# A change to a kernel

A Trainium2 kernel in raw Bass. Each change is traced through the code before it is run; then its result is given, and at the end why.

## The inputs

From the reference program:

~~~python
D_MODEL = 1024
BATCH = 1
SEQ = 512
DEPTH = 1
DEC_BATCH = 8
DEC_SEQ = 16
PAST_LEN = 256
CHUNK = 64
Q_BLOCK = 128
EPS = 1e-6
FOX_HEADS = 8
FOX_HEAD_DIM = 64
FOX_WIDTH = FOX_HEADS * FOX_HEAD_DIM
FORGET_BIAS_INIT = 2.0
MLA_HEADS = 8
MLA_NOPE_DIM = 64
MLA_ROPE_DIM = 32
MLA_V_DIM = 64
MLA_Q_LORA = 256
MLA_KV_LORA = 128
MLA_WIDTH = MLA_HEADS * MLA_V_DIM
ROPE_BASE = 10000.0
MIX_WIDTH = FOX_WIDTH + MLA_WIDTH
OFF_FQ = 0
OFF_FK = OFF_FQ + FOX_WIDTH
OFF_FV = OFF_FK + FOX_WIDTH
OFF_FF = OFF_FV + FOX_WIDTH
OFF_CQ = OFF_FF + FOX_HEADS
OFF_CKV = OFF_CQ + MLA_Q_LORA
OFF_KR = OFF_CKV + MLA_KV_LORA
IN_WIDTH = OFF_KR + MLA_ROPE_DIM
PEER_HEADS = 8
PEER_N_KEYS = 128
PEER_EXPERTS = PEER_N_KEYS * PEER_N_KEYS
PEER_KEY_DIM = 256
PEER_HALF = PEER_KEY_DIM // 2
PEER_TOPK = 16
PEER_TOK_BLOCK = 128
kernel_name = "fox_mla_peer_streaming_step"
F32 = jnp.float32
_drawn_inputs = setup_inputs
def setup_inputs(seed: int = 0) -> dict:
    key = jax.random.key(seed)
    ks = jax.random.split(key, 24)
    n = jax.random.normal
    D = D_MODEL
    return {
        "x_prompt": n(ks[0], (BATCH, SEQ, D), F32),
        "x_sample": n(ks[1], (DEC_BATCH, DEC_SEQ, D), F32),
        "cache_fox_k": n(ks[2], (DEPTH, DEC_BATCH, PAST_LEN, FOX_HEADS, FOX_HEAD_DIM), F32),
        "cache_fox_v": n(ks[3], (DEPTH, DEC_BATCH, PAST_LEN, FOX_HEADS, FOX_HEAD_DIM), F32),
        "cache_fox_logf": jax.nn.log_sigmoid(FORGET_BIAS_INIT + n(ks[4], (DEPTH, DEC_BATCH, PAST_LEN, FOX_HEADS), F32)),
        "cache_mla_ckv": n(ks[5], (DEPTH, DEC_BATCH, PAST_LEN, MLA_KV_LORA), F32),
        "cache_mla_krope": n(ks[6], (DEPTH, DEC_BATCH, PAST_LEN, MLA_ROPE_DIM), F32),
        "g_mix": 1.0 + 0.02 * n(ks[7], (DEPTH, D), F32),
        "w_in": n(ks[8], (DEPTH, D, IN_WIDTH), F32) * D ** -0.5,
        "b_f": FORGET_BIAS_INIT + 0.1 * n(ks[9], (DEPTH, FOX_HEADS), F32),
        "g_q": 1.0 + 0.02 * n(ks[10], (DEPTH, MLA_Q_LORA), F32),
        "w_uq": n(ks[11], (DEPTH, MLA_Q_LORA, MLA_HEADS * (MLA_NOPE_DIM + MLA_ROPE_DIM)), F32) * MLA_Q_LORA ** -0.5,
        "g_kv": 1.0 + 0.02 * n(ks[12], (DEPTH, MLA_KV_LORA), F32),
        "w_ukv": n(ks[13], (DEPTH, MLA_KV_LORA, MLA_HEADS * (MLA_NOPE_DIM + MLA_V_DIM)), F32) * MLA_KV_LORA ** -0.5,
        "w_o": n(ks[14], (DEPTH, MIX_WIDTH, D), F32) * MIX_WIDTH ** -0.5,
        "g_ffn": 1.0 + 0.02 * n(ks[15], (DEPTH, D), F32),
        "w_pq": n(ks[16], (DEPTH, D, PEER_HEADS * PEER_KEY_DIM), F32) * D ** -0.5,
        "peer_sub_keys": n(ks[17], (DEPTH, 2, PEER_HEADS, PEER_N_KEYS, PEER_HALF), F32) * PEER_HALF ** -0.5,
        "peer_u": n(ks[18], (DEPTH, PEER_EXPERTS, D), F32) * D ** -0.5,
        "peer_v": n(ks[19], (DEPTH, PEER_EXPERTS, D), F32) * PEER_HEADS ** -0.5,
        "g_final": 1.0 + 0.02 * n(ks[20], (D,), F32),
    }
def setup_inputs(seed=0):
    import zlib
    import numpy as np
    out = dict(_drawn_inputs(seed))
    spreads = {}
    factors = {'g_mix': 2.823, 'g_q': 6.605, 'g_kv': 3.053, 'g_final': 8.645, 'g_ffn': 5.769}
    for name, (base, spread) in spreads.items():
        noise = np.random.default_rng([zlib.crc32(name.encode()), seed]).standard_normal(out[name].shape)
        drawn = base * np.exp(spread * noise) if base else spread * noise
        out[name] = __import__('jax').numpy.asarray(drawn.astype(out[name].dtype))
    for name, factor in factors.items():
        out[name] = (out[name] * factor).astype(out[name].dtype)
    return out
~~~

## The kernel

This version passes the check below. Parts that the changes do not touch are left out, as marked.

~~~python
from contextlib import ExitStack
import numpy as np
import concourse.bass as bass
from concourse import mybir
F32 = mybir.dt.float32
F32R = mybir.dt.float32r
BF16 = mybir.dt.bfloat16
U32 = mybir.dt.uint32
ALU = mybir.AluOpType
ACT = mybir.ActivationFunctionType
AX = mybir.AxisListType
P = 128
D = 1024
KD = D // P
SEQ, DB, DS, PAST = 512, 8, 16, 256
TP = SEQ // P
T = TP + 1
NT = T * P
FH, HD = 8, 64
MH, NOPE, ROPE, VD = 8, 64, 32, 64
QL, KVL = 256, 128
L = PAST + DS
# ... lines 23 to 25 left out
MLA_SCALE = float(NOPE + ROPE) ** -0.5
PH, NK, TK = 8, 128, 16
# ... lines 28 to 31 left out
NEG = -1e30
GROUP = 2
TD = 3
NTD = TD * P
# ... lines 36 to 45 left out
PARTS = 4
PART = CHUNK // PARTS
LAST_ORDER = [*range(TD, T), *range(TD)]
def peer_step_kernel(nc, t_in, t_out):
    base, end = 16512, 229344
    class Region:
        def __init__(self, at):
            self.at = at
        def __call__(self, name, shape, dtype=F32):
# ... lines 55 to 57 left out
            assert self.at <= end, (name, self.at)
            return t
    with ExitStack() as ctx:
        def sem(name):
            return ctx.enter_context(nc.semaphore(name))
        r = Region(base)
        ident = r("ident", [P, P])
# ... lines 65 to 70 stand in the diff
        selh = r("selh", [P, FH, P], BF16)
        selb = r("selb", [P, DB, P])
        cb = r("cb", [P, 3 * P + DS], BF16)
        gm = r("gm", [P, KD])
        bfb = r("bfb", [P, T, FH])
        gq = r("gq", [P, QL])
        gkv = r("gkv", [P, KVL])
        fv = r("fv", [P, T, FH * HD])
        zt_at = r.at
        zT = r("zT", [P, T, 4, P])
        fqT = r("fqT", [P, 4, NT])
        kt_at = r.at
        kT = r("kT", [P, 4, NT])
        ncT = r("ncT", [P, SEQ])
        nc3 = r("nc3", [P, SEQ], BF16)
        nc_mid = r("nc_mid", [P, SEQ], BF16)
        w_uv = r("w_uv", [P, MH * VD])
        wu_at = r.at
        w_uq = r("w_uq", [P, 2, MH, P])
# ... lines 90 to 100 left out
        qps = z("qps", [P, DB, MH, DS])
        qrs = z("qrs", [P, DB, MH, DS])
# ... lines 103 to 113 left out
        assert wv_at + 4 * KD * FH * HD <= wk_at
        sq = Region(a1.at)("sq", [P, KD, NT])
# ... lines 116 to 121 left out
        h_lo = Region(a_at)("h_lo", [P, KD, NT], F32R)
# ... lines 123 to 125 left out
        wq_lo = Region(wq_at)("wq_lo", [P, KD, FH * HD], F32R)
        h_hi2 = [Region(at)(f"h_hi{n}", [P, KD // 2, NT], F32R) for n, at in enumerate((zt_at, kt_at))]
        def h_hi(k):
            return h_hi2[k // (KD // 2)][:, k % (KD // 2)]
        a2 = Region(a_at)
# ... lines 131 to 139 stand in the diff
        vs = s1("vs", [P, 2, 2, FH * HD])
        ckTs = s1("ckTs", [P, 2, L])
        krTs = s1("krTs", [P, 2, L])
        assert s1.at <= zr_at
        s2 = Region(r2_at)
        kTs = s2("kTs", [P, 2, 4, L])
        vn = s2("vn", [P, 2, FH * HD])
        ckr = s2("ckr", [P, 2, 2, KVL])
        ckn = s2("ckn", [P, 2, KVL])
        lfs = s2("lfs", [P, L])
        ncS = s2("ncS", [P, L])
        assert s2.at <= a_at
# ... lines 152 to 175 left out
        hh = hd("hh", [P, KD, NTD], F32R)
# ... lines 177 to 236 left out
        spill = nc.dram_tensor("gate_matrix", [CHUNKS, P, NK, CHUNK], F32, kind="Internal").ap()
        ps = ctx.enter_context(nc.psum_tensor("ps", [P, 8, 512], F32))
# ... lines 239 to 249 left out
        nc_ready, ncs_ready, lfs_loaded = sem("nc_ready"), sem("ncs_ready"), sem("lfs_loaded")
        mq_done, mq_nope, mq_rope = sem("mq_done"), sem("mq_nope"), sem("mq_rope")
        mk_done, mk_copied, kr_copied = sem("mk_done"), sem("mk_copied"), sem("kr_copied")
        qp_done, qs_ready, qbd_ready = sem("qp_done"), sem("qs_ready"), sem("qbd_ready")
        s_done, max_ready, exp_done, p_ready = sem("s_done"), sem("max_ready"), sem("exp_done"), sem("p_ready")
# ... lines 255 to 261 stand in the diff
            sem(n) for n in ("out_done", "x2_ready", "ss2_ready", "rt2_ready", "h2_ready"))
        h2t_done, h2t_copied = sem("h2t_done"), sem("h2t_copied")
        pq_done, pq_copied, sc_done, sc_copied, sc_read = (
            sem(n) for n in ("pq_done", "pq_copied", "sc_done", "sc_copied", "sc_read"))
# ... lines 266 to 283 left out
        dots_done, gelu_done, wts_ready, half_done, acc_done = (
            sem(n) for n in ("dots_done", "gelu_done", "wts_ready", "half_done", "acc_done"))
        ss3_ready, rt4_ready, y_ready, y_stored = (
            sem(n) for n in ("ss3_ready", "rt4_ready", "y_ready", "y_stored"))
# ... lines 288 to 311 stand in the diff
        block = ctx.enter_context(nc.Block())
        @block.sync
        def _(sp):
            ld = sp.dma_start
            ld(ones[:], t_in["ones"]).then_inc(first_loaded, 16)
            ld(gm[:], t_in["gm"]).then_inc(first_loaded, 16)
            for n in range(2):
                k = slice(n * KD // 2, (n + 1) * KD // 2)
                ld(hT[:, k], t_in["xT"][:, k]).then_inc(x_loaded[n], 16)
            ld(wr[:], t_in["wr"]).then_inc(wr_loaded, 16)
            for dst, name in ((ident, "ident"), (c_rope, "c_rope"), (c_rrow, "c_rrow"),
                              (cb, "cb"), (bfb, "bfb"), (gq, "gq"), (gkv, "gkv")):
                ld(dst[:], t_in[name]).then_inc(c_loaded, 16)
            ld(selh[0:96], t_in["selh"]).then_inc(c_loaded, 16)
            ld(selb[0:DB * FH], t_in["selb"]).then_inc(c_loaded, 16)
# ... lines 327 to 330 left out
            sp.wait_ge(meansq, 1)
# ... lines 332 to 335 left out
            rows = lambda name: t_out[name].rearrange("(t p) c -> p t c", p=P)
# ... lines 337 to 341 left out
            ld(rows("krope"), krl[:, :, 64:64 + ROPE]).then_inc(state_stored, 16)
            sp.wait_ge(state_stored, 16 * 5)
            sp.wait_ge(tr_copied, 10)
            ld(lfs[0:64, 0:PAST], t_in["past_logf"]).then_inc(lfs_loaded, 16)
            new_logf = t_out["logf"][SEQ:NT].rearrange("(b q) h -> b h q", b=DB)
            for b in range(DB):
                ld(lfs[b * FH:(b + 1) * FH, PAST:L], new_logf[b], allow_slow_non_contiguous=True).then_inc(lfs_loaded, 16)
            def load_batch(b):
                s = b % 2
                if b == 0:
                    sp.wait_ge(qs_ready, 3)
                    sp.wait_ge(mk_copied, 8)
                if b >= 2:
                    sp.wait_ge(pv_done, batch_read(b - 2))
                q = batch_loaded[s]
                new = slice(SEQ + b * DS, SEQ + (b + 1) * DS)
                ld(kTs[:, s, :, 0:PAST], t_in["past_k"][b]).then_inc(q, 16)
                ld(vs[:, s], t_in["past_v"][b].rearrange("(j p) c -> p j c", p=P)).then_inc(q, 16)
                ld(vn[0:DS, s], t_out["fv"][new]).then_inc(q, 16)
                ld(ckTs[:, s, 0:PAST], t_in["past_ckvT"][b]).then_inc(q, 16)
# ... lines 362 to 371 stand in the diff
            sp.wait_ge(o_copied, 8)
            sp.wait_ge(lat_copied, 1)
            ld(x2[:], t_in["xr"].rearrange("(t p) c -> p t c", p=P)).then_inc(late_loaded, 16)
            ld(gffn[:], t_in["gffn"]).then_inc(late_loaded, 16)
            ld(gfin[:], t_in["gfin"]).then_inc(late_loaded, 16)
            ld(iota[:], t_in["iota"]).then_inc(late_loaded, 16)
            for h in range(PH):
                if h >= 2:
                    sp.wait_ge(pq_done, h - 1)
                ld(wpq[:, h % 2], t_in["wpq"][h]).then_inc(wpq_loaded[h % 2], 16)
                if h == 1:
                    sp.wait_ge(out_done, T)
# ... lines 384 to 387 left out
            sp.wait_ge(eidx_ready, 1)
            load_u(slice(0, 1), 0)
            sp.sem_inc(stage_free, 2)
# ... lines 391 to 399 left out
            with sp.Fori(0, TG) as t:
                with sp.Fori(0, GI) as j:
# ... lines 402 to 407 left out
                    for step in range(STEPS):
                        n, s = i * STEPS + step, step % PER
                        sp.wait_ge(a_done, n + 1)
                        load_u(bass.ds((n + 1) % BLOCKS, 1), (s + 1) % PER)
                        sp.wait_ge(av_done, n + 1)
                        ld(vb[:, s], t_in["peer_v"][bass.ds(n * P, P), :]).then_inc(vb_loaded[s], 16)
            sp.wait_ge(ub_loaded[0], 16 * (BLOCKS // PER + 1))
            for u, t in enumerate(LAST_ORDER):
                sp.wait_ge(y_ready, u + 1)
                ld(t_out["y"][t * P:(t + 1) * P], yout[:, t]).then_inc(y_stored, 16)
            sp.wait_ge(y_stored, 16 * T)
        @block.gpsimd
        def _(pool):
            links = [0]
            def link(ins):
                links[0] += 1
                ins.then_inc(pool_chain, 1)
                pool.wait_ge(pool_chain, links[0])
            pool.wait_ge(tr_copied, 5)
            pool.wait_ge(proj_done, 23)
            for h in range(MH):
# ... lines 429 to 440 stand in the diff
                s = b % 2
                new = slice(b * DS, (b + 1) * DS)
                if b == 0:
                    pool.wait_ge(state_stored, 16 * 5)
                    pool.wait_ge(qs_ready, 3)
                    pool.wait_ge(mk_copied, 8)
                    pool.wait_ge(tr_copied, 10)
                if b >= 2:
                    pool.wait_ge(pv_done, batch_read(b - 2))
                for i, (dst, src) in enumerate(((kTs[:, s, :, PAST:L], kT[:, :, SEQ + b * DS:SEQ + (b + 1) * DS]),
                                                (ckTs[:, s, PAST:L], zT[:, TP, 2, new]),
                                                (krTs[64:96, s, PAST:L], zT[64:96, TP, 3, new]))):
                    nc.gpsimd.tensor_copy(dst, src).then_inc(new_keys, 1)
                    pool.wait_ge(new_keys, 3 * b + i + 1)
# ... lines 455 to 460 left out
            def decode(pair, parts):
# ... lines 462 to 467 left out
                for c, oh, dst in parts:
# ... lines 469 to 475 left out
                    for s in range(2):
                        ins = nc.gpsimd.tensor_tensor(dst[:, :, bass.ds((pair * 2 + s) * TK, TK)],
# ... lines 478 to 507 left out
        def _(act):
            links = [0]
            A = nc.scalar.activation
            def link(ins):
                links[0] += 1
                ins.then_inc(act_chain, 1)
                act.wait_ge(act_chain, links[0])
# ... lines 515 to 557 left out
            for u in range(10):
                act.wait_ge(tr_done, u + 1)
                bank = ps[:, 6 + u % 2].rearrange("p (c k) -> p c k", c=4)
# ... lines 561 to 564 left out
            for h in range(MH):
                b = 3 * (h % 2)
                act.wait_ge(mq_done, h + 1)
                A(qmT[0:NOPE, h, 0:SEQ], ps[0:NOPE, b], ACT.Copy, scale=MLA_SCALE)
                A(qmT[0:NOPE, h, SEQ:NT], ps[0:NOPE, b + 2, 0:P], ACT.Copy, scale=MLA_SCALE).then_inc(mq_nope, 1)
            for u in range(12):
                act.wait_ge(mk_done, u + 1)
                bank = ps[:, u % 4]
                if u < 8:
                    A(kmT[0:NOPE, u], bank[0:NOPE], ACT.Copy).then_inc(mk_copied, 1)
                else:
                    A(vm[:, u - 8], bank, ACT.Copy).then_inc(mk_copied, 1)
            for g in range(2):
# ... lines 578 to 580 left out
                A(qps[:, :, 4 * g:4 * g + 4, :].rearrange("p b h q -> p h b q"),
                  ps[:, 4 + g].rearrange("p (h b q) -> p h b q", h=4, b=DB), ACT.Copy).then_inc(qs_ready, 1)
            act.wait_ge(mq_rope, MH)
            A(qrs[64:96].rearrange("p b h q -> p h b q"),
# ... lines 585 to 606 stand in the diff
                if n_ >= 2:
                    copy_transposed(n_ - 2)
            for t in range(T):
                act.wait_ge(ss2_ready, t + 1)
                A(small[:, 45 + t:46 + t], small[:, 40 + t:41 + t], ACT.Sqrt, scale=1.0 / D,
                  bias=eps_col[:, 0:1]).then_inc(rt2_ready, 1)
                if t == T - 1:
                    act.wait_ge(h2t_copied, 2 * t)
                    A(hh[:], h2T[:, :, 0:NTD], ACT.Copy).then_inc(hh_ready, 1)
                for g in range(2):
                    act.wait_ge(h2t_done, 2 * t + g + 1)
                    A(h2T[:, 4 * g:4 * g + 4, t * P:(t + 1) * P],
                      ps[:, 4 + g].rearrange("p (c k) -> p c k", c=4), ACT.Copy).then_inc(h2t_copied, 1)
            def copy_queries(h):
# ... lines 621 to 624 left out
                A(pq[:, s, :, 0:SEQ], ps[:, 0:2, :], ACT.Copy)
# ... lines 626 to 645 left out
            def scale_two(quarter):
                act.wait_ge(asel_ones, quarter + 1)
                for k in range(PART - 2, PART):
                    tok = quarter * PART + k
                    ins = A(asel[:, quarter % PARTS, k], asel[:, quarter % PARTS, k], ACT.Copy, scale=gT[:, tok:tok + 1])
# ... lines 651 to 668 left out
            with act.Fori(0, TG) as t:
                with act.Fori(0, GI) as j:
                    i = t * GI + j
                    for step in range(STEPS):
# ... lines 673 to 676 left out
                        A(vh[:, s % 2], vb[:, s], ACT.Copy).then_inc(vh_ready, 1)
                        act.wait_ge(ub_loaded[nxt], 16 * turn + (32 if nxt == 0 else 16))
                        act.wait_ge(a_done, n + 3)
                        A(uh[:, nxt % 2], ub[:, nxt], ACT.Copy).then_inc(uh_ready, 1)
# ... lines 681 to 685 left out
                        A(acth[:, s % 2], actv[:, s % 2], ACT.Copy).then_inc(acth_ready, 1)
            for u, t in enumerate(LAST_ORDER[:TG]):
                act.wait_ge(ss3_ready, u + 1)
                A(small[:, 45 + t:46 + t], small[:, 40 + t:41 + t], ACT.Sqrt, scale=1.0 / D,
                  bias=eps_col[:, 0:1]).then_inc(rt4_ready, 1)
            for t in range(TD):
                act.wait_ge(dense_done, t + 1)
                link(A(yout[:, t], ps[:, 2 * t:2 * t + 2].rearrange("p a b -> p (a b)"), ACT.Square,
                       accum_out=small[:, 40 + t:41 + t]))
                A(small[:, 45 + t:46 + t], small[:, 40 + t:41 + t], ACT.Sqrt, scale=1.0 / D,
                  bias=eps_col[:, 0:1]).then_inc(rt4_ready, 1)
# ... lines 697 to 703 stand in the diff
                mm(ps[:, 0, :], ones[:], sq[:, k, 0:SEQ], start=(k == 0), stop=(k == KD - 1))
                last = mm(ps[:, 1, 0:P], ones[:], sq[:, k, SEQ:NT], start=(k == 0), stop=(k == KD - 1))
            last.then_inc(meansq, 1)
            for n in range(23):
                if n >= 4:
                    pe.wait_ge(proj_copied, n - 3)
                bank = ps[:, 2 + n % 4]
                if n in (0, 5, 10, 15):
                    pe.wait_ge(w_split, n // 5 + 1)
                for k in range(KD):
                    if n == 0:
                        pe.wait_ge(h_split, k + 1)
                    if n < 15:
                        rows = slice(n % 5 * P, (n % 5 + 1) * P)
                        w_hi, w_lo = ((wr_hi, wr_lo), (wk_hi, wk_lo), (wv_hi, wv_lo))[n // 5]
                        out = bank[:, 0:w_hi.shape[2]]
                        a_hi, a_lo, b_hi, b_lo = h_hi(k)[:, rows], h_lo[:, k, rows], w_hi[:, k, :], w_lo[:, k, :]
                    else:
                        c, part = divmod(n - 15, 2)
# ... lines 723 to 727 left out
                    last = mm(out, a_lo, b_hi, start=False, stop=(k == KD - 1))
                last.then_inc(proj_done, 1)
            pe.wait_ge(c_loaded, 16 * 9)
            for u in range(10):
# ... lines 732 to 738 left out
                for c in range(4):
                    last = tr(ps[:, 6 + u % 2, c * P:(c + 1) * P], src[c], ident[:])
# ... lines 741 to 744 left out
            for h in range(MH):
# ... lines 746 to 749 left out
                for k in range(2):
                    on = dict(start=(k == 0), stop=(k == 1))
                    mm(ps[0:96, b, :], w_uq[:, k, h, 0:96], zT[:, 0:TP, k, :], **on)
                    mm(ps[64:96, b + 1, :], w_uq[:, k, h, 96:P], zT[:, 0:TP, k, :], **on)
                for k in range(2):
                    mm(ps[0:96, b + 2, 0:P], w_uq[:, k, h, 0:96], zT[:, TP, k, :], start=(k == 0), stop=(k == 1))
                for k in range(2):
                    last = mm(ps[64:96, b + 2, P:2 * P], w_uq[:, k, h, 96:P], zT[:, TP, k, :],
                              start=(k == 0), stop=(k == 1))
                last.then_inc(mq_done, 1)
            pe.wait_ge(mq_nope, MH)
            pe.wait_ge(mq_rope, MH)
            for u in range(12):
                if u >= 4:
                    pe.wait_ge(mk_copied, u - 3)
                if u < 8:
                    mm(ps[0:NOPE, u % 4], w_uk[:, u], zT[:, 0:TP, 2, :], start=True, stop=True).then_inc(mk_done, 1)
                else:
                    mm(ps[:, u % 4], zT[:, u - 8, 2, :], w_uv[:], start=True, stop=True).then_inc(mk_done, 1)
            for h in range(MH):
                last = mm(ps[:, 4 + h // 4, (h % 4) * P:(h % 4 + 1) * P], w_ukT[0:NOPE, h], qmT[0:NOPE, h, SEQ:NT],
                          start=True, stop=True)
# ... lines 772 to 855 stand in the diff
                    scores(n)
                if 2 <= n < ALL + 2:
# ... lines 858 to 864 stand in the diff
            last.then_inc(up_done, 1)
            def project_out(t):
                if t == 0:
                    pe.wait_ge(wo_loaded, 16)
                    pe.wait_ge(o_copied, 8)
# ... lines 870 to 872 left out
                for j in range(2):
                    for c in range(8):
                        last = mm(ps[:, 2 * (t % 2) + j], oT[:, c, t * P:(t + 1) * P], w_o[:, c, j * 512:(j + 1) * 512],
                                  start=(c == 0), stop=(c == 7))
                last.then_inc(out_done, 1)
            def transpose_h2(t):
                pe.wait_ge(h2_ready, t + 1)
                for g in range(2):
                    if t >= 1:
                        pe.wait_ge(h2t_copied, 2 * (t - 1) + g + 1)
                    for c in range(4):
                        k = 4 * g + c
                        last = tr(ps[:, 4 + g, c * P:(c + 1) * P], h2[:, t, k * P:(k + 1) * P], ident[:])
# ... lines 886 to 896 left out
            def sample_queries(h):
                if h == 0:
                    pe.wait_ge(h2t_copied, 2 * T)
                for c in range(2):
                    for k in range(KD):
                        last = mm(ps[:, 2, c * P:(c + 1) * P], wpq[:, h % 2, k, c * P:(c + 1) * P], h2T[:, k, SEQ:NT],
# ... lines 903 to 992 left out
        def _(dve):
            V = nc.vector
            links = [0]
            def link(ins):
                links[0] += 1
                ins.then_inc(dve_chain, 1)
                dve.wait_ge(dve_chain, links[0])
# ... lines 1000 to 1018 left out
            for t in range(T):
                for q, (off, width) in enumerate(((R_CQ, QL), (R_CKV, KVL))):
                    a = zr[:, t, off:off + width]
                    ins = V.tensor_tensor_reduce(out=(cqn, ckvn)[q][:, t], in0=a, in1=a, scale=1.0, scalar=0.0, op0=ALU.mult,
# ... lines 1023 to 1050 left out
            lf = prob[0:FH, 0, :]
            link(V.tensor_scalar(lf.rearrange("p (t k) -> p t k", t=TP), zT[0:FH, 0:TP, 3, :], -1.0, None, ALU.mult))
            link(V.memset(prob[0:64, 1, :], 1.0))
            link(V.tensor_tensor_scan(ncT[0:FH], prob[0:FH, 1, :], lf, 0.0, ALU.mult, ALU.add))
            rest = prob[0:FH, 0, :]
            link(V.tensor_copy(nc3[0:FH], ncT[0:FH]))
            link(V.tensor_tensor(rest, ncT[0:FH], nc3[0:FH], ALU.subtract))
            link(V.tensor_copy(nc_mid[0:FH], rest))
            V.tensor_copy(nc3[32:32 + FH], nc_mid[0:FH])
            link(V.tensor_tensor(rest, rest, nc_mid[0:FH], ALU.subtract))
            V.tensor_copy(nc3[64:64 + FH], rest).then_inc(nc_ready, 1)
            rr = slice(64, 96)
            for h in range(MH):
                b = 3 * (h % 2)
                dve.wait_ge(mq_done, h + 1)
# ... lines 1066 to 1108 stand in the diff
                if 1 <= n_ <= ALL:
                    normalise(n_ - 1)
                if n_ >= 4:
                    copy_out(n_ - 4)
            dve.wait_ge(up_done, 1)
            V.tensor_copy(oT[:, 4:8, SEQ:NT], ps[:, 7].rearrange("p (c k) -> p c k", c=4)).then_inc(lat_copied, 1)
            dve.wait_ge(late_loaded, 64)
            for t in range(T):
                dve.wait_ge(out_done, t + 1)
                V.tensor_tensor(x2[:, t], x2[:, t], ps[:, 2 * (t % 2):2 * (t % 2) + 2].rearrange("p a b -> p (a b)"),
                                ALU.add).then_inc(x2_ready, 1)
                dve.wait_ge(x2_ready, t + 1)
                V.tensor_tensor_reduce(out=h2[:, t], in0=x2[:, t], in1=x2[:, t], scale=1.0, scalar=0.0, op0=ALU.mult,
                                       op1=ALU.add, accum_out=small[:, 40 + t:41 + t]).then_inc(ss2_ready, 1)
                dve.wait_ge(rt2_ready, t + 1)
                link(V.reciprocal(small[:, 45 + t:46 + t], small[:, 45 + t:46 + t]))
                V.scalar_tensor_tensor(out=h2[:, t], in0=x2[:, t], scalar=small[:, 45 + t:46 + t], in1=gffn[:],
                                       op0=ALU.mult, op1=ALU.mult).then_inc(h2_ready, 1)
            dve.wait_ge(hh_ready, 1)
            V.tensor_tensor(hl[:], h2T[:, :, 0:NTD], hh[:].bitcast(F32), ALU.subtract).then_inc(hl_ready, 1)
# ... lines 1129 to 1131 left out
            def head_pair(pair):
                q = [0]
                def step(ins):
# ... lines 1135 to 1138 left out
                def top16(src, rest, val, idx, read=None):
                    for a, v in zip(src, val):
                        ins = V.max(v[:, 0:8], a)
                    step(ins)
                    for a, r_, v, i_ in zip(src, rest, val, idx):
                        V.max_index(i_[:, 0:8], v[:, 0:8], a)
                        ins = V.match_replace(r_, v[:, 0:8], a, NEG)
# ... lines 1146 to 1148 left out
                    for r_, v in zip(rest, val):
                        ins = V.max(v[:, 8:16], r_)
                    step(ins)
                    for r_, v, i_ in zip(rest, val, idx):
                        ins = V.max_index(i_[:, 8:16], v[:, 8:16], r_)
# ... lines 1154 to 1302 left out
    c_rope = np.stack([cos.T[j % 16], sin.T[j % 16] * sign], 1) * np.float32(MLA_SCALE)
    c_rrow = np.stack([cos, sin]).reshape(2, T, P, 16).transpose(2, 0, 1, 3)
    selh = np.zeros((3, 32, FH, P), mybir.dt.np(BF16))
    selh[:, np.arange(FH), np.arange(FH)] = 1
    selb = np.zeros((DB, FH, DB, FH, DS), np.float32)
# ... lines 1308 to 1311 left out
    fmask = np.where(k <= q, 0, NEG)
    mmask = np.where(k // 64 <= q // 64, 0, NEG)
    nmask = np.where(np.arange(DS)[None] <= q % DS, 0, NEG)
    cb = np.concatenate([np.eye(P), fmask, mmask, nmask], 1).astype(mybir.dt.np(BF16))
# ... lines 1316 to 1351 left out
def kernel(**inputs):
# ... lines 1353 to 1360 left out
    for name, shape in _OUTS.items():
        t_out[name] = nc.dram_tensor(f"out_{name}", shape, F32, kind="ExternalOutput").ap()
# ... lines 1363 to 1370 left out
~~~

## The check

Each version is built for the chip and then run in the instruction-level simulator with its race detector on. The run must end, and the outputs must be finite and agree with the reference within bounds. A version can fail by a data race, a semaphore race, a deadlock, NaN or inf, wrong values, a read of memory that it has not written, or a refusal by the build. The simulator fills memory that was never written with NaN and refuses most reads of bytes that still belong to an earlier tile. The race detector takes semaphore waits and drains, with what follows from them, as order. Queue order serves between TensorE's matmuls and transposes, except in the row-tile case below; on another engine it does not order a compute instruction's write after an earlier compute instruction's read, whatever the distance. It also counts as data races, when nothing orders them, two engines on one PSUM bank and 32-partition quadrant, reads included; two matmuls from different row tiles of one tiling mode into one bank and quadrant; and two Pool instructions in which different Q7 cores both read or both write the same 16 partitions, the cores being counted from each operand's start partition. A wait on an engine's compute instruction covers its earlier compute instructions. Most reads of SBUF or PSUM bytes last written under another tensor's name are refused, padding included.

## Change 1, to the kernel above

~~~diff
--- before.py
+++ after.py
@@ -65,6 +65,7 @@
         ones = r("ones", [P, P])
         small = r("small", [P, 64])
         eps_col = r("eps_col", [P, 8])
+        stat = r("stat", [P, 2, 6])
         late_at = r.at
         c_rope = r("c_rope", [P, 2, NT])
         c_rrow = r("c_rrow", [P, 2, T, ROPE // 2])
@@ -131,9 +132,9 @@
         qmT = a2("qmT", [P, MH, NT])
         kmT = a2("kmT", [P, MH, SEQ])
         vm = a2("vm", [P, TP, MH * VD])
-        prob = a2("prob", [P, 4, SEQ])
-        probT = a2("probT", [P, 3, SEQ])
-        qbd = a2("qbd", [P, 4, DB, FH, DS])
+        prob = a2("prob", [P, 6, SEQ])
+        probT = a2("probT", [P, 2, 2, SEQ])
+        qbd = a2("qbd", [P, 4, DB, 2, DS])
         oT = a2("oT", [P, 8, NT])
         latT = a2("latT", [P, MH, P])
         s1 = Region(wu_at)
@@ -255,7 +256,7 @@
         pt_done, pt_copied, pv_done, o_copied = sem("pt_done"), sem("pt_copied"), sem("pv_done"), sem("o_copied")
         so_copied, lat_copied = sem("so_copied"), sem("lat_copied")
         batch_loaded = [sem("batch_loaded0"), sem("batch_loaded1")]
-        new_keys = sem("new_keys")
+        new_keys, mask_rows = sem("new_keys"), sem("mask_rows")
         up_done = sem("up_done")
         wo_loaded, late_loaded, wpq_loaded = sem("wo_loaded"), sem("late_loaded"), [sem("wpq0"), sem("wpq1")]
         out_done, x2_ready, ss2_ready, rt2_ready, h2_ready = (
@@ -288,24 +289,22 @@
         act_chain, dve_chain, dve_loop, pool_chain = (
             sem(n) for n in ("act_chain", "dve_chain", "dve_loop", "pool_chain"))
         wait_carrier = sem("wait_carrier")
-        UNITS, SAMPLES = 64, 2 * DB
         plan = []
-        for m in range(UNITS):
-            plan.append(("prompt", m))
-            plan += [("sample", k) for k in range(SAMPLES) if 8 + 7 * k // 2 == m + 1]
+        for m in range(32):
+            plan.append(("mla" if m < 16 else "fox", m % 16 // 4, (3, 0, 2, 1)[m % 4]))
+            plan += [("sample", b, 0) for b in range(DB) if 5 + 7 * b // 2 == m + 1]
         ALL = len(plan)
-        assert ALL == UNITS + SAMPLES
-        place = {unit_: n for n, unit_ in enumerate(plan)}
-        def is_prompt(n):
-            return plan[n][0] == "prompt"
-        def unit(n):
-            m = plan[n][1]
-            pair, hh, i = m // 8, m // 4 % 2, m % 4
-            return 1 - pair // 4, pair % 4, hh, i, (i + 1) * P
+        assert ALL == 32 + DB
+        place = {step: n for n, step in enumerate(plan)}
+        FOX_START, MLA_STOP = place["fox", 0, 3], place["mla", 3, 1] + 1
         def keys_of(n):
-            return unit(n)[4] if is_prompt(n) else L
+            kind, _, i = plan[n]
+            return L if kind == "sample" else (i + 1) * P
+        def pair_of(n):
+            kind, c, _ = plan[n]
+            return (kind == "fox") * 4 + c
         def batch_read(b):
-            return place["sample", 2 * b + 1] + 1
+            return place["sample", b, 0] + 1
         square = [P, 2 * T, TK, TK]
         def both(x):
             return x[:].rearrange("p s t k -> p (s t) k" if len(x.shape) == 4 else "p s t a b -> p (s t) a b")
@@ -362,10 +361,9 @@
                 ld(krTs[64:96, s, 0:PAST], t_in["past_krT"][b]).then_inc(q, 16)
                 ld(ckr[:, s], t_in["past_ckv"][b].rearrange("(j p) c -> p j c", p=P)).then_inc(q, 16)
                 ld(ckn[0:DS, s], t_out["ckv"][new]).then_inc(q, 16)
-            mla_read = place["prompt", UNITS // 2 - 1] + 1
             for b in range(DB):
-                if b >= 2 and batch_read(b - 3 if b > 2 else 0) <= mla_read < batch_read(b - 2):
-                    sp.wait_ge(pv_done, mla_read)
+                if b >= 2 and batch_read(b - 3 if b > 2 else 0) <= MLA_STOP < batch_read(b - 2):
+                    sp.wait_ge(pv_done, MLA_STOP)
                     ld(w_o[:], t_in["w_o"]).then_inc(wo_loaded, 16)
                 load_batch(b)
             sp.wait_ge(up_done, 1)
@@ -429,12 +427,23 @@
                 nc.gpsimd.tensor_copy(kmT[64:96, h, :].rearrange("p (t k) -> p t k", t=TP),
                                       zT[64:96, 0:TP, 3, :]).then_inc(kr_copied, 1)
                 pool.wait_ge(kr_copied, h + 1)
+            first, second = ([x.rearrange("p h (i k) -> p h i k", i=TP)[:, :, :, y * 64:(y + 1) * 64]
+                              for x in (qmT[96:96 + TP, :, 0:SEQ], kmT[96:96 + TP])] for y in range(2))
+            tile_of = ident[96:96 + TP, 96:96 + TP].unsqueeze(1).unsqueeze(3).broadcast_to([TP, MH, TP, 64])
+            nc.gpsimd.memset(second[0], 0.0).then_inc(mask_rows, 1)
+            pool.wait_ge(mask_rows, 1)
+            nc.gpsimd.memset(first[1], 0.0).then_inc(mask_rows, 1)
+            pool.wait_ge(mask_rows, 2)
+            nc.gpsimd.tensor_copy(first[0], tile_of).then_inc(mask_rows, 1)
+            pool.wait_ge(mask_rows, 3)
+            nc.gpsimd.tensor_scalar(second[1], tile_of, NEG, None, ALU.mult).then_inc(mask_rows, 1)
+            pool.wait_ge(mask_rows, 4)
             link(nc.gpsimd.memset(qbd[:], 0.0))
             pool.wait_ge(proj_copied, 23)
             for c in range(4):
                 for hh in range(2):
                     rows = slice(64 * hh, 64 * hh + 64)
-                    nc.gpsimd.tensor_copy(qbd[rows, c, :, 2 * c + hh, :],
+                    nc.gpsimd.tensor_copy(qbd[rows, c, :, hh, :],
                                           fqT[rows, c, SEQ:NT].rearrange("p (b q) -> p b q", b=DB)).then_inc(qbd_ready, 1)
                     pool.wait_ge(qbd_ready, 2 * c + hh + 1)
             for b in range(DB):
@@ -585,22 +594,22 @@
               qmT[64:96, :, SEQ:NT].rearrange("p h (b q) -> p h b q", b=DB), ACT.Copy).then_inc(qs_ready, 1)
             def exponentials(n):
                 nk = keys_of(n)
-                act.wait_ge(max_ready, n + 1)
-                if n >= 4:
-                    act.wait_ge(pt_done, n - 3)
-                A(prob[:, n % 4, 0:nk], ps[:, n % 3, 0:nk], ACT.Exp, bias=small[:, 32 + n % 4:33 + n % 4],
-                  accum_out=small[:, 36 + n % 4:37 + n % 4]).then_inc(exp_done, 1)
+                if n >= 3:
+                    act.wait_ge(pt_done, n - 2)
+                for u in (2 * n, 2 * n + 1):
+                    act.wait_ge(max_ready, u + 1)
+                    A(prob[:, u % 6, 0:nk], ps[:, u % 3, 0:nk], ACT.Exp, bias=stat[:, 0, u % 6:u % 6 + 1],
+                      accum_out=stat[:, 1, u % 6:u % 6 + 1]).then_inc(exp_done, 1)
             def copy_transposed(n):
                 act.wait_ge(pt_done, n + 1)
-                if n >= 3:
-                    act.wait_ge(pv_done, n - 2)
-                bank = ps[:, 3 + n % 2]
-                if is_prompt(n):
+                if n >= 2:
+                    act.wait_ge(pv_done, n - 1)
+                if plan[n][0] != "sample":
                     nk = keys_of(n)
-                    A(probT[:, n % 3, 0:nk], bank[:, 0:nk], ACT.Copy).then_inc(pt_copied, 1)
+                    A(probT[:, n % 2, :, 0:nk], ps[:, 3:5, 0:nk], ACT.Copy).then_inc(pt_copied, 1)
                 else:
-                    A(probT[:, n % 3, 0:PAST], bank[:, 0:PAST], ACT.Copy)
-                    A(probT[0:DS, n % 3, PAST:PAST + P], bank[0:DS, PAST:PAST + P], ACT.Copy).then_inc(pt_copied, 1)
+                    A(probT[:, n % 2, :, 0:PAST], ps[:, 3:5, 0:PAST], ACT.Copy)
+                    A(probT[0:DS, n % 2, :, PAST:PAST + P], ps[0:DS, 3:5, PAST:PAST + P], ACT.Copy).then_inc(pt_copied, 1)
             for n_ in range(ALL + 2):
                 if n_ < ALL:
                     exponentials(n_)
@@ -697,7 +706,7 @@
         @block.tensor
         def _(pe):
             mm, tr = nc.tensor.matmul, nc.tensor.transpose
-            identb, fmask, mmask, nmask = cb[:, 0:P], cb[:, P:2 * P], cb[:, 2 * P:3 * P], cb[:, 3 * P:3 * P + DS]
+            identb, fmask, nmask = cb[:, 0:P], cb[:, P:2 * P], cb[:, 3 * P:3 * P + DS]
             pe.wait_ge(first_loaded, 32)
             for k in range(KD):
                 pe.wait_ge(squares, k + 1)
@@ -772,84 +781,83 @@
                 if h % 4 == 3:
                     last.then_inc(qp_done, 1)
             def scores(n):
-                bank = ps[:, n % 3]
-                if n >= 3:
-                    pe.wait_ge(exp_done, n - 2)
+                banks = [ps[:, (2 * n + x) % 3] for x in range(2)]
+                if n >= 1:
+                    pe.wait_ge(exp_done, 2 * n - 1)
                 if n == 0:
                     pe.wait_ge(mk_copied, 12)
                     pe.wait_ge(kr_copied, MH)
-                if n == place["prompt", UNITS // 2]:
+                    pe.wait_ge(mask_rows, 4)
+                if n == FOX_START:
                     pe.wait_ge(nc_ready, 1)
-                if is_prompt(n):
-                    kind, c, hh, i, nk = unit(n)
-                    h = 2 * c + hh
-                    diag = bank[:, i * P:(i + 1) * P]
-                    if kind == 0:
-                        rows = slice(64 * hh, 64 * hh + 64)
-                        mm(bank[:, 0:nk], fqT[rows, c, i * P:(i + 1) * P], kT[rows, c, 0:nk], start=True, stop=False)
-                        mm(bank[:, 0:nk], selh[0:96, h], nc3[0:96, 0:nk], start=False, stop=False)
-                        mm(diag, identb, fmask, start=False, stop=True).then_inc(s_done, 1)
-                    else:
-                        mm(bank[:, 0:nk], qmT[0:96, h, i * P:(i + 1) * P], kmT[0:96, h, 0:nk], start=True, stop=False)
-                        mm(diag, identb, mmask, start=False, stop=True).then_inc(s_done, 1)
+                kind, c, i = plan[n]
+                nk = keys_of(n)
+                if kind == "mla":
+                    for x in range(2):
+                        mm(banks[x][:, 0:nk], qmT[0:96 + TP, 2 * c + x, i * P:(i + 1) * P], kmT[0:96 + TP, 2 * c + x, 0:nk],
+                           start=True, stop=True).then_inc(s_done, 1)
                     return
-                b, kind = divmod(plan[n][1], 2)
-                s = b % 2
-                if kind == 0:
-                    pe.wait_ge(batch_loaded[s], 16 * 7 * (b // 2 + 1))
-                    pe.wait_ge(new_keys, 3 * (b + 1))
-                    if b == 0:
-                        pe.wait_ge(qbd_ready, 8)
-                        pe.wait_ge(ncs_ready, 1)
-                        pe.wait_ge(qs_ready, 3)
-                    for c in range(4):
-                        mm(bank[:, 0:L], qbd[:, c, b].rearrange("p h q -> p (h q)"), kTs[:, s, c], start=(c == 0), stop=False)
-                    mm(bank[:, 0:L], selb[0:64, b], ncS[0:64], start=False, stop=False)
-                    mm(bank[:, PAST:L], identb, nmask, start=False, stop=True).then_inc(s_done, 1)
-                else:
-                    mm(bank[:, 0:L], qps[:, b].rearrange("p h q -> p (h q)"), ckTs[:, s], start=True, stop=False)
-                    mm(bank[:, 0:L], qrs[64:96, b].rearrange("p h q -> p (h q)"), krTs[64:96, s],
-                       start=False, stop=True).then_inc(s_done, 1)
+                if kind == "fox":
+                    for x in range(2):
+                        rows = slice(64 * x, 64 * x + 64)
+                        mm(banks[x][:, 0:nk], fqT[rows, c, i * P:(i + 1) * P], kT[rows, c, 0:nk], start=True, stop=False)
+                    for x in range(2):
+                        mm(banks[x][:, 0:nk], selh[0:96, 2 * c + x], nc3[0:96, 0:nk], start=False, stop=False)
+                        mm(banks[x][:, i * P:nk], identb, fmask, start=False, stop=True).then_inc(s_done, 1)
+                    return
+                b, s = c, c % 2
+                pe.wait_ge(batch_loaded[s], 16 * 7 * (b // 2 + 1))
+                pe.wait_ge(new_keys, 3 * (b + 1))
+                if b == 0:
+                    pe.wait_ge(qbd_ready, 8)
+                    pe.wait_ge(ncs_ready, 1)
+                    pe.wait_ge(qs_ready, 3)
+                for c in range(4):
+                    mm(banks[0][32 * c:32 * c + 32, 0:L], qbd[:, c, b].rearrange("p h q -> p (h q)"), kTs[:, s, c],
+                       start=True, stop=False)
+                mm(banks[0][:, 0:L], selb[0:64, b], ncS[0:64], start=False, stop=False)
+                mm(banks[0][:, PAST:L], identb, nmask, start=False, stop=True).then_inc(s_done, 1)
+                mm(banks[1][:, 0:L], qps[:, b].rearrange("p h q -> p (h q)"), ckTs[:, s], start=True, stop=False)
+                mm(banks[1][:, 0:L], qrs[64:96, b].rearrange("p h q -> p (h q)"), krTs[64:96, s],
+                   start=False, stop=True).then_inc(s_done, 1)
             def transpose_probabilities(n):
                 pe.wait_ge(p_ready, n + 1)
-                if n >= 2:
-                    pe.wait_ge(pt_copied, n - 1)
+                if n >= 1:
+                    pe.wait_ge(pt_copied, n)
                 nk = keys_of(n)
-                for c in range((nk + P - 1) // P):
-                    w = min(P, nk - c * P)
-                    last = tr(ps[0:w, 3 + n % 2, c * P:(c + 1) * P], prob[:, n % 4, c * P:c * P + w], ident[:])
+                for x in range(2):
+                    for k in range((nk + P - 1) // P):
+                        w = min(P, nk - k * P)
+                        last = tr(ps[0:w, 3 + x, k * P:(k + 1) * P], prob[:, (2 * n + x) % 6, k * P:k * P + w], ident[:])
                 last.then_inc(pt_done, 1)
             def values(n):
                 pe.wait_ge(pt_copied, n + 1)
-                pT = probT[:, n % 3]
-                if is_prompt(n):
-                    kind, c, hh, i, nk = unit(n)
-                    pair = plan[n][1] // 8
-                    if plan[n][1] % 8 == 0 and pair >= 2:
+                pT = probT[:, n % 2]
+                kind, c, i = plan[n]
+                if kind != "sample":
+                    pair = pair_of(n)
+                    if i == 3 and pair >= 2:
                         pe.wait_ge(o_copied, pair - 1)
-                    rows = slice(64 * hh, 64 * hh + 64)
                     for k in range(i + 1):
-                        v = (fv, vm)[kind][:, k, (2 * c + hh) * 64:(2 * c + hh + 1) * 64]
-                        last = mm(ps[rows, 5 + pair % 2, i * P:(i + 1) * P], v, pT[:, k * P:(k + 1) * P],
-                                  start=(k == 0), stop=(k == i))
+                        for x in range(2):
+                            v = (vm if kind == "mla" else fv)[:, k, (2 * c + x) * 64:(2 * c + x + 1) * 64]
+                            last = mm(ps[64 * x:64 * x + 64, 5 + pair % 2, i * P:(i + 1) * P], v, pT[:, x, k * P:(k + 1) * P],
+                                      start=(k == 0), stop=(k == i))
                     last.then_inc(pv_done, 1)
                     return
-                m = plan[n][1]
-                b, kind = divmod(m, 2)
-                s = b % 2
-                if m >= 1:
-                    pe.wait_ge(so_copied, m)
-                bank = ps[:, 7]
-                for c in range(4 if kind == 0 else 1):
+                b, s = c, c % 2
+                if b >= 1:
+                    pe.wait_ge(so_copied, b)
+                for c in range(4):
                     for k in range(3):
                         rows = slice(0, P if k < 2 else DS)
-                        on = dict(start=(k == 0), stop=(k == 2))
-                        if kind == 0:
-                            v = vs[:, s, k, c * P:(c + 1) * P] if k < 2 else vn[0:DS, s, c * P:(c + 1) * P]
-                            last = mm(bank[:, 32 * c:32 * c + 32], v, pT[rows, k * P + 32 * c:k * P + 32 * c + 32], **on)
-                        else:
-                            v = ckr[:, s, k] if k < 2 else ckn[0:DS, s]
-                            last = mm(bank[:, 0:P], v, pT[rows, k * P:(k + 1) * P], **on)
+                        v = vs[:, s, k, c * P:(c + 1) * P] if k < 2 else vn[0:DS, s, c * P:(c + 1) * P]
+                        mm(ps[:, 7, 32 * c:32 * c + 32], v, pT[rows, 0, k * P + 32 * c:k * P + 32 * c + 32],
+                           start=(k == 0), stop=(k == 2))
+                for k in range(3):
+                    rows = slice(0, P if k < 2 else DS)
+                    v = ckr[:, s, k] if k < 2 else ckn[0:DS, s]
+                    last = mm(ps[:, 7, P:2 * P], v, pT[rows, 1, k * P:(k + 1) * P], start=(k == 0), stop=(k == 2))
                 last.then_inc(pv_done, 1)
             for n in range(ALL + 3):
                 if n < ALL:
@@ -858,7 +866,7 @@
                     transpose_probabilities(n - 2)
                 if n >= 3:
                     values(n - 3)
-            pe.wait_ge(so_copied, SAMPLES)
+            pe.wait_ge(so_copied, DB)
             for h in range(MH):
                 last = mm(ps[64 * (h % 2):64 * (h % 2) + 64, 7, (h // 2) * P:(h // 2 + 1) * P],
                           w_uv[:, h * VD:(h + 1) * VD], latT[:, h], start=True, stop=True)
@@ -1066,43 +1074,43 @@
                 t1, t2 = prob[rr, 2], prob[rr, 3]
                 V.tensor_tensor(t1, ps[rr, b], c_rope[rr, 0, 0:SEQ], ALU.mult)
                 V.tensor_tensor(t2, ps[rr, b + 1], c_rope[rr, 1, 0:SEQ], ALU.mult)
-                V.tensor_tensor(probT[rr, 0, 0:P], ps[rr, b + 2, 0:P], c_rope[rr, 0, SEQ:NT], ALU.mult)
-                link(V.tensor_tensor(probT[rr, 1, 0:P], ps[rr, b + 2, P:2 * P], c_rope[rr, 1, SEQ:NT], ALU.mult))
+                V.tensor_tensor(probT[rr, 0, 0, 0:P], ps[rr, b + 2, 0:P], c_rope[rr, 0, SEQ:NT], ALU.mult)
+                link(V.tensor_tensor(probT[rr, 0, 1, 0:P], ps[rr, b + 2, P:2 * P], c_rope[rr, 1, SEQ:NT], ALU.mult))
                 V.tensor_tensor(qmT[rr, h, 0:SEQ], t1, t2, ALU.add)
-                V.tensor_tensor(qmT[rr, h, SEQ:NT], probT[rr, 0, 0:P], probT[rr, 1, 0:P], ALU.add).then_inc(mq_rope, 1)
+                V.tensor_tensor(qmT[rr, h, SEQ:NT], probT[rr, 0, 0, 0:P], probT[rr, 0, 1, 0:P], ALU.add).then_inc(mq_rope, 1)
                 dve.wait_ge(mq_rope, h + 1)
             dve.wait_ge(lfs_loaded, 16 * (1 + DB))
             link(V.tensor_scalar(lfs[0:64], lfs[0:64], -1.0, None, ALU.mult))
             V.tensor_tensor_scan(ncS[0:64], prob[0:64, 1, 0:L], lfs[0:64], 0.0, ALU.mult, ALU.add).then_inc(ncs_ready, 1)
             dve.wait_ge(ncs_ready, 1)
             def row_max(n):
-                dve.wait_ge(s_done, n + 1)
-                V.tensor_reduce(small[:, 32 + n % 4:33 + n % 4], ps[:, n % 3, 0:keys_of(n)], AX.X, ALU.max,
-                                negate=True).then_inc(max_ready, 1)
+                for u in (2 * n, 2 * n + 1):
+                    dve.wait_ge(s_done, u + 1)
+                    V.tensor_reduce(stat[:, 0, u % 6:u % 6 + 1], ps[:, u % 3, 0:keys_of(n)], AX.X, ALU.max,
+                                    negate=True).then_inc(max_ready, 1)
             def normalise(n):
-                dve.wait_ge(exp_done, n + 1)
-                q = small[:, 36 + n % 4:37 + n % 4]
-                link(V.reciprocal(q, q))
-                pr = prob[:, n % 4, 0:keys_of(n)]
-                V.tensor_scalar(pr, pr, q, None, ALU.mult).then_inc(p_ready, 1)
+                dve.wait_ge(exp_done, 2 * n + 2)
+                x = 2 * n % 6
+                link(V.reciprocal(stat[:, 1, x:x + 2], stat[:, 1, x:x + 2]))
+                for x in (x, x + 1):
+                    pr = prob[:, x, 0:keys_of(n)]
+                    ins = V.tensor_scalar(pr, pr, stat[:, 1, x:x + 1], None, ALU.mult)
+                ins.then_inc(p_ready, 1)
             def copy_out(n):
+                kind, c, i = plan[n]
+                if kind != "sample":
+                    if i == 1:
+                        dve.wait_ge(pv_done, n + 1)
+                        V.tensor_copy(oT[:, 4 * (kind == "mla") + c, 0:SEQ], ps[:, 5 + pair_of(n) % 2]).then_inc(o_copied, 1)
+                    return
                 dve.wait_ge(pv_done, n + 1)
-                if is_prompt(n):
-                    if plan[n][1] % 8 == 7:
-                        kind, c = unit(n)[:2]
-                        V.tensor_copy(oT[:, 4 * kind + c, 0:SEQ], ps[:, 5 + plan[n][1] // 8 % 2]).then_inc(o_copied, 1)
-                    return
-                b, kind = divmod(plan[n][1], 2)
-                bank = ps[:, 7, 0:P]
-                new = slice(SEQ + b * DS, SEQ + (b + 1) * DS)
-                if kind == 0:
-                    for hh in range(2):
-                        rows = slice(64 * hh, 64 * hh + 64)
-                        ins = V.tensor_copy(oT[rows, 0:4, new],
-                                            bank[rows].rearrange("p (c x) -> p c x", c=4)[:, :, DS * hh:DS * hh + DS])
-                    ins.then_inc(so_copied, 1)
-                else:
-                    V.tensor_copy(latT[:, :, b * DS:(b + 1) * DS], bank.rearrange("p (h q) -> p h q", h=MH)).then_inc(so_copied, 1)
+                new = slice(SEQ + c * DS, SEQ + (c + 1) * DS)
+                for x in range(2):
+                    rows = slice(64 * x, 64 * x + 64)
+                    V.tensor_copy(oT[rows, 0:4, new],
+                                  ps[rows, 7, 0:P].rearrange("p (c x) -> p c x", c=4)[:, :, DS * x:DS * x + DS])
+                V.tensor_copy(latT[:, :, c * DS:(c + 1) * DS],
+                              ps[:, 7, P:2 * P].rearrange("p (h q) -> p h q", h=MH)).then_inc(so_copied, 1)
             for n_ in range(ALL + 4):
                 if n_ < ALL:
                     row_max(n_)
~~~

### Trace

1. The diff, hunk by hunk.
 - `stat` [P, 2, 6], 48 bytes, is new before `late_at`.
 - `prob` goes from 4 to 6 slots, `probT` from 3 slots to 2 pairs, `qbd` from 8 heads to 2 per chunk; `oT` and `latT` move.
 - New semaphore `mask_rows`.
 - `plan` now has steps of two units (two heads, or a sample's fox and MLA halves): 32 + 8 steps.
 - The `w_o` load condition uses `MLA_STOP`.
 - Pool writes rows 96:100 of `qmT` and `kmT`, and a narrower `qbd`.
 - ACT, PE and DVE loops: banks 0-2 by unit, 3-4 both per step, 5-6 by pair, 7 for samples; counts of `s_done`, `max_ready`, `exp_done` are per unit, those of `p_ready`, `pt_done`, `pt_copied`, `pv_done` per step.

2. Space. `prob` adds 4096 B, `probT` goes from 6144 to 8192 (+2048), `qbd` from 16384 to 4096 (-12288). The a2 region shrinks by 6144 B. `stat` adds 64 B (its 48 rounded up to a multiple of 32) to everything after it; the total cannot be formed from the printed lines, and the growth is small.

3. Plan by hand. `5 + 7 * b // 2` gives 5, 8, 12, 15, 19, 22, 26, 29, so samples sit at places 5, 9, 14, 18, 23, 27, 32, 36. ALL = 40 and the assert holds. `place["mla", 3, 1]` is 15 + 4 = 19, so `MLA_STOP` = 20 and `FOX_START` = 20. `batch_read` is 6, 10, 15, 19, 24, 28, 33, 37. The `w_o` condition is true only at b = 6 (19 <= 20 < 24). At b = 6, `load_batch` then waits for 24. Nothing is loaded twice or skipped.

4. Mask rows. The comprehension gives first = [qmT half 0, kmT half 0], second = [qmT half 1, kmT half 1]. Query half 0 of tile i holds 1 in row i; key half 1 of tile i' holds NEG in row i'; the other halves are 0. The product is NEG only for i = i', query half 0, key half 1. `mmask` is `k // 64 <= q // 64` allowed, so exactly that quarter was masked. Values agree.
 `tile_of` is [4, 8, 4, 64] from `ident[96:100, 96:100]`, diagonal. Is `ident` loaded for Pool? Pool waits `tr_copied` 5, ACT waited `tr_done`, and PE waited `c_loaded` 144 before its first transpose. Closed.

5. Were those bytes another tensor's? `qmT` starts where `h_lo` does, both 20480 B. PE's last read of `h_lo` is before `proj_done` 23, which Pool waits for. The read `qmT[0:96 + TP, ...]` covers rows 0:64 (ACT), 64:96 (DVE), 96:100 (Pool), all under that name. `kmT` likewise, all 512 columns of rows 96:100. PE waits `mask_rows` 4 at n = 0, and `mq_nope`, `mq_rope`, `kr_copied` were waited. All four Pool operations use one core (partitions 96-99) and each is followed by a wait; SBUF operands only.

6. Score banks. Step n uses banks (2n)%3 and (2n+1)%3, last used by units 2n-3 and 2n-2. `exp_done >= 2n - 1` covers units up to 2n-2. n = 1: banks 2 and 0, unit 0 is finished. n = 20: banks 1 and 2, units 37 and 38, wait 39. n = 39: banks 0 and 1, units 75 and 76, wait 77. DVE's read of a bank precedes ACT's through `max_ready`. Step 0's banks were read under `mk_copied` 12.

7. Row tiles in fox: rows 0:64 go to banks[0], rows 64:128 to banks[1]; different banks. The next step that puts the other row tile there is ordered by `exp_done`, since s_done, max and exp lie between. Inside a bank the follow-ups have K = 96 and K = 128, another mode. Does x = 1's group survive the interleave? Its start clears only its own bank. Closed.

8. Sample scores. `qbd[:, c, b]` is [128, 32], output partitions 32c to 32c+31 with start in each quadrant. Per the Trainium skill's PSUM page, `first_mm` clears bits only in the quadrants written, so the four starts do not disturb each other and together set columns 0:272 in all quadrants. `selb` and `nmask` then add. Output row 32c + 16hh + q equals 16h + q, the old layout. `qbd` zeros come from the linked memset. A start at 96 is a legal column tile by the TensorE page.

9. `stat` and `prob`. Units 2n, 2n+1 use slots 2(n%3) and +1. ACT waits `pt_done >= n - 2`, so transposes of step n-3 are finished, and with them `normalise(n - 3)`. This frees both `prob` and `stat[:, 1]`. DVE rewrites `stat[:, 0, u % 6]` after s_done of u, which PE issued after exp of unit u-6. `normalise` waits 2n+2 and its reciprocal is linked; `for x in (x, x + 1)` evaluates the tuple first. For n < 3, `prob` was used by DVE's scans, all before `row_max(0)`, whose count ACT waits for.

10. Transposes. Banks 3 and 4 are both rewritten after `pt_copied >= n`. At n = 0, bank 4 was read by ACT's `qps` copy, earlier than the exp that leads to `p_ready` 1. ACT copies `ps[:, 3:5, 0:nk]`, all written. For a sample the third block is 16 rows, columns 256:384, and the copy takes rows 0:16. `probT[:, n % 2]` was read by values(n-2), waited by `pv_done >= n - 1`.

11. Values. Order 3, 0, 2, 1 makes i == 3 first and i == 1 last in each pair; `copy_out` acts at i == 1. The bank reuse wait is `o_copied >= pair - 1`. The interleaved x groups write quadrants 0-1 and 2-3, so starts are independent; finished columns keep their data when bits are cleared. Samples: columns 32c in 0:128, then 128:256; groups are closed in turn. `so_copied >= b`, one increment on the last of three DVE copies, covers the earlier ones. The final wait `so_copied` DB = 8 matches. `4 * (kind == "mla")` matches the old `4 * kind`.

12. Deadlock? PE iteration n: scores(n) needs exp(n-1), which needs `pt_done` n-3, transposes up to n-4, issued earlier. transposes(n-2) need normalise(n-2) at DVE iteration n-1 and copy_transposed(n-3) at ACT iteration n-1, which needs `pt_done` n-2 and `pv_done` n-4; both issued by PE iteration n-1. values(n-3) may need copy_out(m) at DVE iteration m+4, so m <= n-4: consecutive samples are at least 4 places apart and the pair before last ends 5 or more earlier. Last trips: PE runs to n = 42, values(39); DVE to 43, copy_out(39). No cycle.

13. Setup. Pool's mask block needs nothing from the score loop, and `ncs_ready` still precedes `row_max(0)`. DVE's rope scratch `probT[rr, 0, 0]` and `[rr, 0, 1]` is disjoint from t1, t2 in `prob` slots 2, 3; the link remains.

14. Weighing. No fault was found. The riskiest new access is PE's read of `qmT` and `kmT` rows 96:100, closed by `pe.wait_ge(mask_rows, 4)`; next the banks shared by three units, closed by `exp_done >= 2n - 1`. What remains is the unseen layout that shifts by 64 bytes and any unseen user of the moved a2 tensors. The forecast is a pass.

Verdict before the run: it passes the check (chance of passing: 85 in 100).

### Result

The version passed the check. It also gave the right result on a Trainium2 chip.

## Why change 1 passed

A near version failed with a data race:

~~~text
RaceCondition: Serialization hazard (Pool instruction with Q7 core 0 writing SBUF partitions 96-111 then Pool instruction with Q7 core 6 writing SBUF partitions 96-111): the earlier instruction is Pool instruction #17 and engine Pool is only synchronized with Pool instructions through #12 when the current instruction issues; two Q7 cores both reading, or both writing, the same 16 SBUF partitions at the same time can corrupt data and hang the Pool engine (seen on trn2 hardware). Make the Pool engine wait for the earlier instruction's completion before it issues the current one.
Earlier instruction:
[cut]
~~~

From that version to this one:

~~~diff
--- before.py
+++ after.py
@@ -432,7 +432,11 @@
             tile_of = ident[96:96 + TP, 96:96 + TP].unsqueeze(1).unsqueeze(3).broadcast_to([TP, MH, TP, 64])
             nc.gpsimd.memset(second[0], 0.0).then_inc(mask_rows, 1)
+            pool.wait_ge(mask_rows, 1)
             nc.gpsimd.memset(first[1], 0.0).then_inc(mask_rows, 1)
+            pool.wait_ge(mask_rows, 2)
             nc.gpsimd.tensor_copy(first[0], tile_of).then_inc(mask_rows, 1)
+            pool.wait_ge(mask_rows, 3)
             nc.gpsimd.tensor_scalar(second[1], tile_of, NEG, None, ALU.mult).then_inc(mask_rows, 1)
+            pool.wait_ge(mask_rows, 4)
             link(nc.gpsimd.memset(qbd[:], 0.0))
             pool.wait_ge(proj_copied, 23)
@@ -779,5 +783,5 @@
             def scores(n):
                 banks = [ps[:, (2 * n + x) % 3] for x in range(2)]
-                if n >= 2:
+                if n >= 1:
                     pe.wait_ge(exp_done, 2 * n - 1)
                 if n == 0:
~~~

The easiest place to break is the Pool block that writes rows 96 to 99 of `qmT` and `kmT`. These operands start at partition 96. By the rule in the check, cores are counted from the operand's start, so core 0 writes 96-111's first rows. The next instruction, `link(nc.gpsimd.memset(qbd[:], 0.0))`, starts at partition 0 and covers 128 partitions, so core 6 writes 96-111. Different bytes do not help: two cores writing the same 16 partitions are the hazard.

The Trainium skill's GPSIMD page says consecutive Pool instructions are no barrier between cores. A wait on completion or an explicit drain is, and here that is the wait `pool.wait_ge(mask_rows, 4)`, which stands before the `qbd` memset.

The near version lacked all four `mask_rows` waits on Pool. It also skipped PE's `exp_done` wait at n = 1, where unit 3 reuses unit 0's bank 0; that is a separate gap, which this message does not report. Its message names core 0, then core 6, both writing 96-111, with Pool synchronised only through #12 and the earlier instruction #17. The pair is likely the last mask write, `nc.gpsimd.tensor_scalar(second[1], ...)`, and the `qbd` memset, since the operands are cut. The four mask writes all start at 96 and so share core 0. For this core hazard the fourth wait is therefore the essential one; a version with it alone was not run.

The trace in hindsight. The forecast was right. Step 5 came nearest to the deciding place: it noted that all four mask operations use one core and that each is followed by a wait. It never set them against the `qbd` memset, where partitions 96-111 pass from core 0 to core 6. Step 14 named PE's read of rows 96:100 as riskiest, and PE's wait does not protect against the Pool conflict. The plan places, `batch_read`, the 6144 B shrink and the bank waits recount correctly. The total space and unseen users of the moved tensors rested on left-out lines; the build and the pass settle that doubt for this version.

To carry over. When a change adds Pool instructions whose operands start at a nonzero partition, count the Q7 cores from each operand's start and compare with the neighbouring Pool instructions. Where different cores both read or both write the same 16 partitions, look for a Pool wait on the earlier one, even if the bytes are disjoint.
